# A change to a kernel

A Trainium2 kernel in raw Bass. Each change is traced through the code before it is run; then its result is given, and at the end why.

## The inputs

From the reference program:

~~~python
D_MODEL = 1024
BATCH = 1
SEQ = 1024
DEPTH = 1
MEM_LEN = 256
MLA_HEADS = 8
MLA_NOPE = 64
MLA_ROPE = 32
MLA_V = 64
MLA_Q_RANK = 256
MLA_KV_RANK = 128
FOX_HEADS = 8
FOX_HEAD_DIM = 64
MIX_WIDTH = MLA_HEADS * MLA_V + FOX_HEADS * FOX_HEAD_DIM
IN_COLS = MLA_Q_RANK + MLA_KV_RANK + MLA_ROPE + 3 * FOX_HEADS * FOX_HEAD_DIM + FOX_HEADS
X_HEADS = 4
X_HEAD_DIM = D_MODEL // X_HEADS
N_EXPERTS = 32
TOP_K = 4
D_EXPERT = D_MODEL
SWIGLU_LIMIT = 7.0
SWIGLU_ALPHA = 1.702
ROPE_THETA = 10000.0
Q_BLOCK = 128
EPS = 1e-6
kernel_name = "hymba_mla_fox_memxattn_moe"
_drawn_inputs = setup_inputs
def setup_inputs(seed: int = 0) -> dict:
    key = jax.random.key(seed)
    ks = jax.random.split(key, 32)
    f32 = jnp.float32
    L = DEPTH
    nrm = lambda k, shape, fan_in: jax.random.normal(k, shape, f32) * (fan_in ** -0.5)
    gain = lambda k, shape: 1.0 + 0.02 * jax.random.normal(k, shape, f32)
    small = lambda k, shape: 0.01 * jax.random.normal(k, shape, f32)
    return {
        "x": jax.random.normal(ks[0], (BATCH, SEQ, D_MODEL), f32),
        "mem": jax.random.normal(ks[1], (BATCH, MEM_LEN, D_MODEL), f32),
        "ln_mix": gain(ks[2], (L, D_MODEL)),
        "w_in": nrm(ks[3], (L, D_MODEL, IN_COLS), D_MODEL),
        "q_norm": gain(ks[4], (L, MLA_Q_RANK)),
        "w_q_up": nrm(ks[5], (L, MLA_Q_RANK, MLA_HEADS * (MLA_NOPE + MLA_ROPE)), MLA_Q_RANK),
        "kv_norm": gain(ks[6], (L, MLA_KV_RANK)),
        "w_kv_up": nrm(ks[7], (L, MLA_KV_RANK, MLA_HEADS * (MLA_NOPE + MLA_V)), MLA_KV_RANK),
        "b_forget": jax.random.uniform(ks[8], (L, FOX_HEADS), f32, minval=1.0, maxval=4.0),
        "g_out_mla": gain(ks[9], (L, MLA_HEADS * MLA_V)),
        "g_out_fox": gain(ks[10], (L, FOX_HEADS * FOX_HEAD_DIM)),
        "w_o": nrm(ks[11], (L, MIX_WIDTH, D_MODEL), MIX_WIDTH),
        "ln_cross": gain(ks[12], (L, D_MODEL)),
        "mem_norm": gain(ks[13], (L, D_MODEL)),
        "w_xq": nrm(ks[14], (L, D_MODEL, D_MODEL), D_MODEL),
        "w_mem_kv": nrm(ks[15], (L, D_MODEL, 2 * D_MODEL), D_MODEL),
        "w_xo": nrm(ks[16], (L, D_MODEL, D_MODEL), D_MODEL),
        "ln_ffn": gain(ks[17], (L, D_MODEL)),
        "w_router": nrm(ks[18], (L, D_MODEL, N_EXPERTS), D_MODEL),
        "b_router": small(ks[19], (L, N_EXPERTS)),
        "w_gate_up": nrm(ks[20], (L, N_EXPERTS, D_MODEL, 2 * D_EXPERT), D_MODEL),
        "b_gate_up": small(ks[21], (L, N_EXPERTS, 2 * D_EXPERT)),
        "w_down": nrm(ks[22], (L, N_EXPERTS, D_EXPERT, D_MODEL), D_EXPERT),
        "b_down": small(ks[23], (L, N_EXPERTS, D_MODEL)),
        "ln_final": gain(ks[24], (D_MODEL,)),
    }
def setup_inputs(seed=0):
    import zlib
    import numpy as np
    out = dict(_drawn_inputs(seed))
    spreads = {}
    factors = {'ln_cross': 5.987,
     'mem_norm': 4.406,
     'b_gate_up': 39.974,
     'b_down': 45.84,
     'ln_final': 8.115,
     'ln_ffn': 5.517,
     'b_router': 6.986}
    for name, (base, spread) in spreads.items():
        noise = np.random.default_rng([zlib.crc32(name.encode()), seed]).standard_normal(out[name].shape)
        drawn = base * np.exp(spread * noise) if base else spread * noise
        out[name] = __import__('jax').numpy.asarray(drawn.astype(out[name].dtype))
    for name, factor in factors.items():
        out[name] = (out[name] * factor).astype(out[name].dtype)
    return out
~~~

## The kernel

This version passes the check below. Parts that the changes do not touch are left out, as marked.

~~~python
from contextlib import ExitStack
import concourse.bass as bass
import numpy as np
from concourse import mybir
F32 = mybir.dt.float32
BF16 = mybir.dt.bfloat16
I32 = mybir.dt.int32
U32 = mybir.dt.uint32
ALU = mybir.AluOpType
ACT = mybir.ActivationFunctionType
AX = mybir.AxisListType.X
P = 128
EPS = 1e-6
MASKED = -1e30
class Handoff:
    def __init__(self, sem, name):
        self.full = sem(name + "_full")
        self.free = sem(name + "_free")
        self.base = 0
    def after(self, fills):
        later = object.__new__(Handoff)
        later.full, later.free, later.base = self.full, self.free, self.base + fills
# ... lines 23 to 26 left out
    S.T, S.D = x.shape[1:]
    S.NT, S.KD = S.T // P, S.D // P
    S.M = mem.shape[1]
    S.MT = S.M // P
    S.QR, S.KR, S.RO = 256, 128, 32
    S.H, S.DN, S.DV = 8, 64, 64
    S.DQ = S.DN + S.RO
    S.FW = S.H * S.DV
    S.LAT = S.QR + S.KR + S.RO + S.H
    S.IN = S.LAT + 3 * S.FW
    S.XH, S.XD = 4, S.D // 4
    S.E = w_router.shape[-1]
    S.TOP = 4
    S.CAP = 256
    S.MORE = S.T * S.TOP // (S.CAP + 1)
    S.ITEMS = S.E + S.MORE
    S.CLASSES = 6
    return S
def build(nc, S, a, out):
    T, D, NT, KD, H, FW, E, CAP = S.T, S.D, S.NT, S.KD, S.H, S.FW, S.E, S.CAP
    ctx = ExitStack()
    with ctx:
        def sem(name):
            return ctx.enter_context(nc.semaphore(name))
        base = (nc.sbuf_base + 63) // 64 * 64
# ... lines 52 to 60 left out
        keep = Region(0, 15)
        const = keep("const", [P, S.NCONST])
        ident, tri, mask = const[:, 0:P], const[:, P:2 * P], const[:, 2 * P:3 * P]
# ... lines 64 to 67 left out
        before_b = keep("before_b", [P, P], BF16)
        ones_b = keep("ones_b", [P, P], BF16)
        ones = keep("ones", [P, P])
        gains = keep("gains", [P, 4 * KD + 3 + KD])
        g_mix, g_cross, g_mem, g_ffn = (gains[:, k * KD:(k + 1) * KD] for k in range(4))
        g_lat, g_out = gains[:, 4 * KD:4 * KD + 3], gains[:, 4 * KD + 3:]
        bf_row = keep("bf_row", [P, H])
        br_row = keep("br_row", [P, E])
        key = keep("key", [P, NT, E])
        mv = keep("mv", [P, NT, 2], BF16)
# ... lines 78 to 85 stand in the diff
        spent_at = keep.at
        w_r_at = keep.at
        w_r = keep("w_r", [P, KD, E])
        ident_x, mask_x = (nc.alloc_sbuf_tensor_at(n, [P, P], BF16, offset=w_r_at + 2 * P * k)
                           for k, n in enumerate(("ident_x", "mask_x")))
        rn_t_at = keep.at
        rn_t = keep("rn_t", [P, KD, P])
        spent_end = keep.at
        lg = keep("lg", [P, NT, E])
        xscale = keep("xscale", [P, NT])
        cnt = keep("cnt", [P, E])
        bounds = keep("bounds", [P, S.CLASSES], I32)
        keep.at, keep_at = spent_at, keep.at
# ... lines 99 to 103 left out
        keep.at = keep_at
        h_res = Region(15, 47)("h_res", [P, NT, D])
# ... lines 106 to 204 left out
        part = r("part", [P, NT, E])
# ... lines 206 to 215 left out
        SLOTS = 6
        slots = [Region(95 + 16 * c, 111 + 16 * c)(f"slot{c}", [P, KD, 512]) for c in range(SLOTS)]
        r = Region(63, 95)
        act_t = r("act_t", [P, KD, CAP])
        y_t = r("y_t", [P, KD, CAP])
# ... lines 221 to 228 left out
        b_dn = r("b_dn", [P, E * KD])
        glu = [r(f"glu{b}", [P, CAP]) for b in range(2)]
        lin = [r(f"lin{b}", [P, CAP]) for b in range(2)]
        sig = [r(f"sig{b}", [P, CAP]) for b in range(2)]
# ... lines 233 to 236 left out
        sidx = r("sidx", [P, 4], I32)
        share = r("share", [P, 2])
        ov = r("ov", [P, 8, NQ])
# ... lines 240 to 250 stand in the diff
        def scratch(name, shape, dt=F32):
            return nc.dram_tensor(name, shape, dt, kind="Internal").ap()
        d_q = scratch("d_q", [H, S.DQ, T])
# ... lines 254 to 260 left out
        d_sum = scratch("d_sum", [T, D])
        d_gate = scratch("d_gate", [T * E, 1])
        bank = [ctx.enter_context(nc.psum_tensor(f"bank{b}", [P, 512], F32)) for b in range(4)]
        wide = [ctx.enter_context(nc.psum_tensor(f"wide{b}", [P, 1024], F32)) for b in range(2)]
# ... lines 265 to 269 left out
        pp2 = [wide[0][:, 0:512], wide[0][:, 512:1024]]
# ... lines 271 to 296 left out
        def b_groups():
            used, at_, plan, rows_ = [0, 0], 0, [], []
# ... lines 299 to 355 left out
        a_ss, a_rstd, a_lss, a_lrstd = sem("a_ss"), sem("a_rstd"), sem("a_lss"), sem("a_lrstd")
        a_xt, a_latn, a_latt = sem("a_xt"), sem("a_latn"), sem("a_latt")
        a_pu = [Handoff(sem, f"a_pu{b}") for b in range(2)]
        a_pc = Handoff(sem, "a_pc")
        a_fz, a_fl, a_logf = sem("a_fz"), sem("a_fl"), sem("a_logf")
        a_up, a_qk = sem("a_up"), sem("a_qk")
# ... lines 362 to 371 left out
        b_v, b_gain = sem("b_v"), sem("b_gain")
# ... lines 373 to 393 left out
        x_hnt, x_qx, x_h = sem("x_hnt"), sem("x_qx"), sem("x_h")
# ... lines 395 to 402 left out
        def x_use(kinds, kind, i):
# ... lines 404 to 407 left out
            first, second = (places.index((kind, u)) + 1 for u in (t, t + 1))
# ... lines 409 to 420 left out
        def further_blocks(eng, body, at_first, at_last, some=None):
            some = any_further(eng) if some is None else some
            with eng.If(some > 0):
                at_first()
                with eng.Fori(E, S.ITEMS) as i:
                    active = eng.value_load(items[0:1, 2, bass.ds(i, 1)], min_val=0, max_val=1)
                    with eng.If(active > 0):
                        body(i)
                barrier(eng, 5)
                at_last()
# ... lines 431 to 437 stand in the diff
        r_st = sem("r_st")
        r_rank = sem("r_rank")
# ... lines 440 to 444 left out
        e_left = sem("e_left")
        e_sidx, e_share = sem("e_sidx"), sem("e_share")
# ... lines 447 to 452 stand in the diff
        assert F_TILES[-1][1] == NT
        def apart(eng):
            eng.sem_inc(passed, 1)
# ... lines 456 to 459 left out
        def _(sp):
# ... lines 461 to 492 left out
            def store_qk(i):
# ... lines 494 to 499 left out
                sp.dma_start(d_k[:, S.DN:, now].rearrange("h d t -> d h t"),
                             st_kr[:, :].unsqueeze(1).to_broadcast([S.RO, H, P])).then_inc(a_st[KR_].free, 16)
# ... lines 502 to 536 left out
            def mix_store(h, hd, last=False):
                s = hd % 2
                sp.wait_ge(mix_full, mix_full_done + S.XH * h + hd + 1)
                sp.dma_start(d_vw[hd * S.M:(hd + 1) * S.M, bass.ds(h * MIX, MIX)].rearrange("(u m) n -> m u n", u=S.MT),
                             mix_out[last][s][:, :, :]).then_inc(mix_free[s], 16)
# ... lines 542 to 593 left out
                sp.dma_start(d_xn[t * P:(t + 1) * P, :], rn[:, t, :]).then_inc(r_st, 16)
            for t in range(NT):
                if t >= 2:
# ... lines 597 to 606 stand in the diff
            def expert_of(i):
                return sp.value_load(items[0:1, 0, bass.ds(i, 1)], min_val=0, max_val=E - 1)
            sp.wait_ge(r_st, 16 * NT)
            sp.wait_ge(r_chosen, LISTED)
            first = expert_of(0)
            load(slots[0][:, :, :], expert_part(0, first), e_w[0].full)
            sp.wait_ge(e_xg, 32)
# ... lines 614 to 622 stand in the diff
                    load(slots[c][:, :, :], expert_part(c, e), e_w[c].full)
            def sp_item(i):
                refill(i, expert_of(i))
            with sp.Fori(1, E) as i:
                sp_item(i)
            def rows_for_norm():
                for t in range(NT):
                    load(h_out[:, t, :], d_sum[t * P:(t + 1) * P, :], f_in[t])
            def normed_rows(first):
                for t in range(NT):
                    sp.wait_ge(f_o, first + t + 1)
# ... lines 634 to 644 left out
        def _(po):
# ... lines 646 to 659 left out
            po.tensor_copy(ident_b[:, :], ident).then_inc(init, 1)
# ... lines 661 to 664 left out
            po.tensor_tensor(before_b[:, :], tri, ident, ALU.subtract).then_inc(init, 1)
            po.wait_ge(a_ss, 1)
            power(mem_ss[:, 5:6], mem_ss[:, 4:5], D, 1).then_inc(a_rstd, 1)
            barrier(po, 1)
            def a_latent(i):
                po.wait_ge(a_lss, i + 1)
                apart(po)
                power(st_a[:, 6:7], st_a[:, 2:3], S.QR, 1)
                power(st_a[:, 7:8], st_a[:, 3:4], S.KR, 1).then_inc(a_lrstd, 1)
            def a_pre(i):
                po.wait_ge(a_ss, i + 1)
# ... lines 676 to 678 left out
                po.tensor_copy(rstd_a[:, bass.ds(i, 1)], st_a[:, 4:5]).then_inc(a_rstd, 1)
# ... lines 680 to 684 left out
            po.sem_inc(b_all.free, 1)
# ... lines 686 to 714 left out
            gain(W_O_FIRST, KD).then_inc(b_gain, 1)
# ... lines 716 to 723 left out
            po.sem_inc(x_row.free, 1)
# ... lines 725 to 735 left out
            def r_rows(i):
                po.wait_ge(x_h, i + 1)
# ... lines 738 to 763 left out
                        out=xg[:, hb, :], out_offset=None, in_=d_xn,
                        in_offset=bass.IndirectOffsetOnAxis(ap=gidx[:, hb:hb + 1], axis=0),
                        bounds_check=T - 1, oob_is_err=False).then_inc(e_xg, 16)
# ... lines 767 to 787 stand in the diff
                for hb in range(2):
                    po.indirect_dma_start(
                        out=share[:, hb:hb + 1], out_offset=None, in_=d_gate,
                        in_offset=bass.IndirectOffsetOnAxis(ap=sidx[:, 2 + hb:3 + hb], axis=0),
                        bounds_check=T * E - 1, oob_is_err=False).then_inc(e_share, 16)
            def scatter(i):
                po.wait_ge(e_y.full, i + 1)
                apart(po)
                for hb in range(2):
                    po.indirect_dma_start(
                        out=d_sum, out_offset=bass.IndirectOffsetOnAxis(ap=sidx[:, hb:hb + 1], axis=0),
                        in_=y_sb[:, hb, :], in_offset=None,
                        bounds_check=T - 1, oob_is_err=False, compute_op=ALU.add).then_inc(e_y.free, 16)
                po.wait_ge(e_y.free, 32 * (i + 1))
                po.sem_inc(e_left, 1)
            po.sem_inc(e_left, 1)
            gather(1)
            po.wait_ge(s_st, 16 * (NT + 1))
# ... lines 806 to 815 left out
            def norm_factors(first):
                for n, (t0, t1) in enumerate(F_TILES):
                    po.wait_ge(f_mean, f_mean_done + first + n + 1)
# ... lines 819 to 832 left out
            def put_last_rows():
# ... lines 834 to 838 left out
                po.sem_inc(e_left, 1)
# ... lines 840 to 846 left out
        def _(ac):
# ... lines 848 to 851 left out
            for t in range(S.MT):
                ac.wait_ge(m_rs, t + 1)
                ac.activation(mem_n[:, t, :], mem_sb[:, t, :], ACT.Copy, scale=mem_ss[:, 2 + t:3 + t]).then_inc(m_n, 1)
            ac.wait_ge(a_x.full, 16)
            ac.activation(wide[1][:, :], x_sb[:, :], ACT.Square, accum_out=mem_ss[:, 4:5])
            ac.drain().then_inc(a_ss, 1)
            ac.wait_ge(a_rstd, 1)
            ac.activation(x_sb[:, :], x_sb[:, :], ACT.Copy, scale=mem_ss[:, 5:6])
            ac.drain().then_inc(a_scaled, 1)
            ac.sem_inc(a_x.free, 1)
            barrier(ac, 1)
            for g in range(7):
                ac.sem_inc(a_st[g].free, A_STORES[g])
            for hd in (a_pc, *a_pu, *b_in, b_cneg, *b_s):
                ac.sem_inc(hd.free, 1)
            def a_pre(i):
                ac.wait_ge(a_x.full, 16 * (i + 1))
                ac.activation(sq_a[:, :], x_sb[:, :], ACT.Square, accum_out=st_a[:, 0:1])
                ac.drain().then_inc(a_ss, 1)
                ac.sem_inc(a_x.free, 1)
            def x_scaled(i):
                ac.wait_ge(a_rstd, i + 1)
# ... lines 874 to 876 left out
            def turned_out(gs, i):
                for g in gs:
# ... lines 879 to 881 left out
                    ac.activation(st_q[g][:, :, :], pt[b][0:top, :].rearrange("p (h t) -> p h t", h=4),
                                  ACT.Copy).then_inc(a_pt[b].free, 1)
                    ac.drain().then_inc(a_st[g].full, 1)
            def a_main(i, more):
                ac.wait_ge(a_fz, i + 1)
# ... lines 887 to 889 left out
                ac.drain().then_inc(a_lss, 1)
                ac.activation(fz[:, 2, :], fz[:, 1, :], ACT.Exp)
                ac.drain()
                ac.activation(fz[:, 3, :], fz[:, 2, :], ACT.Ln, bias=1.0).then_inc(a_fl, 1)
# ... lines 894 to 906 left out
                for g in range(2):
                    ac.wait_ge(a_pu[g].full, 2 * i + 1)
                    ac.activation(q_sb[:, hq * g:hq * (g + 1), :],
                                  bank_u(g)[:, 0:hq * S.DQ].rearrange("p (h c) -> p h c", h=hq),
                                  ACT.Copy, scale=-SCALE[0]).then_inc(a_pu[g].free, 1)
                ac.drain().then_inc(a_up, 1)
                ac.wait_ge(a_pu[0].full, 2 * i + 2)
                ac.wait_ge(a_st[KN].free, a_st_free(KN, i))
                ac.activation(st_kn.rearrange("p c t -> p (c t)"), bank_u(0), ACT.Copy).then_inc(a_pu[0].free, 1)
# ... lines 916 to 923 left out
                ac.activation(v_fox[:, bass.ds(i, 1), :].rearrange("p o c -> p (o c)"), pp[1][:, :],
                              ACT.Copy).then_inc(a_pp[1].free, 1)
# ... lines 926 to 943 left out
            def b_second(h, p, a_):
                y, i = B_PAIRS[p]
                if i >= 4:
                    b, k = B_PLAN[p][a_][1]
                    ac.wait_ge(b_pt[b].full, b_pt[b].base + B_PT[b] * h + k)
                    ac.activation(prob_t[0][a_][:, 4:i + 1, :].rearrange("p k t -> p (k t)"), pt[b][:, 0:(i - 3) * P],
                                  ACT.Copy).then_inc(b_pt[b].free, 1)
                    ac.drain().then_inc(b_pta, 1)
            def b_out(h, p):
# ... lines 953 to 955 left out
                ac.activation(o_t[:, bass.ds(h + y * HP, 1), i * P:(i + 1) * P].rearrange("p o t -> p (o t)"), pp[b][:, 0:P],
                              ACT.Copy).then_inc(b_po[b].free, 1)
# ... lines 958 to 980 left out
            for s in range(2):
                ac.sem_inc(mix_free[s], 16)
# ... lines 983 to 985 left out
            for hd in c_w:
                ac.sem_inc(hd.free, 1)
# ... lines 988 to 993 left out
            for hd in (x_s, *x_w):
                ac.sem_inc(hd.free, 1)
            def x_square(i):
                ac.wait_ge(x_h, i + 1)
# ... lines 998 to 1008 left out
            def x_queries(i):
                for g in range(2):
                    ac.wait_ge(x_pp[g].full, x_pp_use(g, i))
                    ac.activation(qx_t[:, 4 * g:4 * g + 4, :].rearrange("p k t -> p (k t)"), pp[g][:, :],
                                  ACT.Copy).then_inc(x_pp[g].free, 1)
                ac.drain().then_inc(x_qx, 1)
            def x_body(i, before, more=True):
                ac.wait_ge(x_nm, i + 1)
                apart(ac)
                for hh in range(S.XH):
                    e = ac.activation(px[:, hh, :], wide[0][:, hh * S.M:(hh + 1) * S.M], ACT.Exp,
                                      bias=st_x[:, 8 + hh:9 + hh], scale=xscale[:, bass.ds(i, 1)],
# ... lines 1021 to 1027 left out
                if before is not None:
                    r_rows(before)
# ... lines 1030 to 1034 left out
            x_body(NT - 1, NT - 2, False)
            x_square(NT - 1)
            r_rows(NT - 1)
# ... lines 1038 to 1058 stand in the diff
                for g in range(4):
                    b, k = g % 2, g // 2 + 1
                    ac.wait_ge(e_rows[b].full, rows_use(b, i, k, more_shares > 0))
                    hb, half_d = g // 2, g % 2
                    ac.activation(y_sb[:, hb, half_d * 512:(half_d + 1) * 512], wide[1][:, b * 512:(b + 1) * 512],
                                  ACT.Copy, scale=share[:, hb:hb + 1]).then_inc(e_rows[b].free, 1)
                ac.drain().then_inc(e_y.full, 1)
            def nothing_back():
                for b in range(2):
                    ac.wait_ge(e_rows[b].full, rows_use(b, -1, 2))
                    ac.sem_inc(e_rows[b].free, 1)
            def squares(tiles, use):
                for t in tiles:
# ... lines 1072 to 1078 stand in the diff
                    if m == 1 and before is not None:
                        rows_back(before)
                    if m == 1 and first:
                        nothing_back()
                    if last and m >= 6:
                        squares(((0, 1), (2, 3, 4, 5, 6, 7))[m - 6], 2)
                for m in range(KD):
                    b, k = (m // 2) % 2, m // 4 + 1
                    if m % 2 == 0:
                        ac.wait_ge(e_dn[b].full, 2 * i + k)
                    if last:
                        if m % 2 == 1:
                            ac.sem_inc(e_dn[b].free, 1)
# ... lines 1092 to 1118 stand in the diff
        def _(pe):
            def transposes(dst, srcs, idn):
                for j, s in enumerate(srcs):
                    m = pe.transpose(dst[0:s.shape[-1], j * P:j * P + s.shape[0]], s, idn)
                return m
            def product(dst, parts, n=None):
                n = n or len(parts)
                for k, (l, r_) in enumerate(parts):
# ... lines 1127 to 1132 left out
            for t in range(S.MT):
                pe.wait_ge(m_n, t + 1)
                for g in range(KD // 4):
                    b = n % 2
                    pe.wait_ge(m_pt[b].free, n // 2 + 1)
                    transposes(pt[b], [mem_n[:, t, (4 * g + j) * P:(4 * g + j + 1) * P] for j in range(4)],
                               ident).then_inc(m_pt[b].full, 1)
# ... lines 1140 to 1162 left out
            def turn(use, b, srcs):
                pe.wait_ge(a_pt[b].free, use)
                return transposes(pt[b], srcs, ident).then_inc(a_pt[b].full, 1)
# ... lines 1166 to 1182 left out
            def turn_queries(i):
                pe.wait_ge(a_qk, i + 1)
                for g in (Q0, Q1):
                    turn(a_st_use(g, i), A_ST[g][0], [q_sb[:, 4 * g + j, :] for j in range(4)])
            def a_tile(i, more):
                pe.wait_ge(a_xt, i + 1)
# ... lines 1189 to 1193 left out
                pe.wait_ge(a_latt, i + 1)
# ... lines 1195 to 1210 left out
                pe.wait_ge(a_logf, i + 1)
# ... lines 1212 to 1256 left out
            def turned(h, p, a_):
                i = B_PAIRS[p][1]
                pe.wait_ge(b_p[a_], NP * h + p + 1)
                for g, (b, k) in enumerate(B_PLAN[p][a_]):
                    pe.wait_ge(b_pt[b].free, b_pt[b].base + B_PT[b] * h + k)
                    transposes(pt[b], [prob[a_][:, j * P:(j + 1) * P] for j in range(4 * g, min(4 * g + 4, i + 1))],
                               ident).then_inc(b_pt[b].full, 1)
            def turned_sums(h, y):
# ... lines 1265 to 1267 left out
                transposes(pt[b], [rr[:, y * NP:(y + 1) * NP]], ident).then_inc(b_pt[b].full, 1)
# ... lines 1269 to 1334 left out
            def x_turn(i, kind):
                last = kind == "R" and isinstance(i, int) and i == NT - 1
# ... lines 1337 to 1369 left out
            def x_logits(i):
                pe.wait_ge(r_rnt, i + 1)
                pe.wait_ge(x_w[0].free, x_w_use(0, "L", i))
                product(wide[1][:, 0:E], [(rn_t[:, k, :], w_r[:, k, :]) for k in range(KD)]).then_inc(x_w[0].full, 1)
# ... lines 1374 to 1382 left out
            def x_body(i, before, done, ahead=2):
# ... lines 1384 to 1397 left out
                for g in range(2):
                    pe.wait_ge(x_pt[g].free, x_pt_use(g, "P", i))
                    transposes(pt[g], [px[:, c // S.MT, (c % S.MT) * P:(c % S.MT + 1) * P]
                                       for c in range(4 * g, 4 * g + 4)], ident).then_inc(x_pt[g].full, 1)
# ... lines 1402 to 1457 left out
            def rows_free(b, i, k, beyond=False):
                pe.wait_ge(e_rows[b].free, rows_use(b, i, k, beyond))
            def e_turn_out(i, groups=range(4), beyond=False):
                pe.wait_ge(e_yt, i + 2)
                for g in groups:
# ... lines 1463 to 1465 left out
                    transposes(wide[1][:, b * 512:(b + 1) * 512],
                               [y_t[:, 4 * hd + j, hb * P:(hb + 1) * P] for j in range(4)], ident)\
                        .then_inc(e_rows[b].full, 1)
            def no_second_rows():
                for b in range(2):
                    pe.sem_inc(e_rows[b].full, 1)
# ... lines 1472 to 1482 left out
            def down(i, m, w, k0=0, k1=KD, first=False):
# ... lines 1484 to 1490 left out
                if m % 2 == 1:
                    x.then_inc(e_dn[b].full, 1)
            def e_down_first(i, w):
                pe.wait_ge(e_w[4].full, 16 * (i + 1))
                for m in (0, 2):
                    pe.wait_ge(e_dn[m // 2].free, 2 * i + 1)
# ... lines 1497 to 1499 left out
            def e_down(i, ms, w):
                for m in ms:
                    if m == 4:
                        pe.wait_ge(e_w[5].full, 16 * (i + 1))
                    if m >= 4 and m % 2 == 0:
                        pe.wait_ge(e_dn[m // 2 % 2].free, 2 * i + 2)
                    down(i, m, w)
            def e_rows_down(i, turn_in):
                for hd in range(2):
                    pe.wait_ge(e_w[4 + hd].full, 16 * (i + 1))
                    rows_free(hd, i, 1)
# ... lines 1511 to 1526 stand in the diff
                return pe.value_load(items[0:1, 1, bass.ds(i, 1)], min_val=0, max_val=CAP)
            def whole(i, before, w, n_before, later, look_ahead=None):
# ... lines 1529 to 1531 left out
                if before is not None:
                    if_second(n_before, lambda: e_turn_out(before, (0, 1)), nothing)
                e_gate_up(i, 2, 3, w)
                if before is not None:
# ... lines 1536 to 1555 left out
            for c in range(S.CLASSES - 1):
                if c == 3:
                    e_index(0)
                below.append(pe.value_load(bounds[0:1, c:c + 1], min_val=0, max_val=E))
            below.append(E)
            pe.wait_ge(r_ex, 3)
# ... lines 1562 to 1570 stand in the diff
            assert E <= 2 ** LEVELS
            def item(w):
                i, n, n_before = pe.snap(at), pe.snap(held), pe.snap(held_before)
                later = pe.snap(held_later)
                def look_ahead():
                    pe.reg_mov(held_before, n)
                    pe.reg_mov(held, later)
# ... lines 1578 to 1583 stand in the diff
                with pe.Fori(0, 2):
                    with pe.If_lt(at, end):
                        if level == 1:
# ... lines 1587 to 1589 left out
            for c, w in enumerate(reversed(WIDTHS)):
                up_to(below[c], w, LEVELS)
            assert S.T * S.TOP <= E * P
# ... lines 1593 to 1597 left out
        def _(ve):
# ... lines 1599 to 1601 left out
            for hd in (*m_pt, *m_pp):
                ve.sem_inc(hd.free, 1)
# ... lines 1604 to 1629 left out
            def x_copies_a(i):
# ... lines 1631 to 1634 left out
                ve.drain().then_inc(a_xt, 1)
                ve.sem_inc(a_x.free, 1)
            def a_tile(i, more):
# ... lines 1638 to 1645 left out
                ve.drain().then_inc(a_fz, 1)
# ... lines 1647 to 1650 left out
                c1, s1 = ci.rearrange("p o c -> p (o c)"), si.rearrange("p o c -> p (o c)")
# ... lines 1652 to 1656 left out
                ve.wait_ge(a_lrstd, i + 1)
# ... lines 1658 to 1661 left out
                ve.wait_ge(a_fl, i + 1)
# ... lines 1663 to 1665 left out
                ve.drain().then_inc(a_logf, 1)
                ve.wait_ge(a_pt[0].full, a_pt[0].base + A_PT[0] * i + 2)
                scaled(lat_t[:, :, :], pt[0][:, 0:3 * P], g_lat, 3, P)
                ve.drain().then_inc(a_latt, 1)
# ... lines 1670 to 1672 left out
                ve.wait_ge(a_up, i + 1)
# ... lines 1674 to 1679 left out
                ve.drain().then_inc(a_qk, 1)
# ... lines 1681 to 1694 left out
            def row_low(h, p, a_):
# ... lines 1696 to 1699 left out
                if y == 0:
                    ve.tensor_reduce(low[:, n:n + 1], wide[a_][:, 0:L], AX, ALU.min)
                    ve.drain().then_inc(b_low, 1)
                    if p == NT - 1 and a_ == 1:
                        ve.sem_inc(b_in[0].free, 1)
                else:
# ... lines 1706 to 1712 left out
                    if p == NP - 1 and a_ == 1:
                        ve.sem_inc(b_in[1].free, 1)
                        ve.sem_inc(b_cneg.free, 1)
# ... lines 1716 to 1772 left out
            for n, (t, y) in enumerate(C_ITEMS):
# ... lines 1774 to 1777 left out
                for g in range(2):
                    src, hd, use = c_place(n, g)
                    at_ = h_res[:, t, g * 512:(g + 1) * 512]
# ... lines 1781 to 1787 left out
            def x_residual(i):
# ... lines 1789 to 1793 left out
                ve.drain().then_inc(x_h, 1)
            def r_copies(i):
# ... lines 1796 to 1800 left out
                if not (isinstance(i, int) and i == NT - 1):
                    ve.sem_inc(x_row.free, 1)
            def r_logits(i):
# ... lines 1804 to 1806 left out
                ve.scalar_tensor_tensor(out=lg_now[:, :], in0=wide[1][:, 0:E], scalar=rstd[:, bass.ds(RN + i, 1)],
                                        in1=br_row[:, :], op0=ALU.mult, op1=ALU.add).then_inc(x_w[0].free, 1)
# ... lines 1809 to 1877 left out
            ve.sem_inc(r_chosen, 1)
# ... lines 1879 to 1904 left out
            def expert_at(i):
                return ve.value_load(items[0:1, 0, bass.ds(i, 1)], min_val=0, max_val=E - 1)
# ... lines 1907 to 1932 left out
            first = expert_at(0)
            hots(0, first)
            indices(0, first)
            ve.tensor_copy(ixp[:, :], ixs[:, :])
            ve.wait_ge(r_ex, 2)
            ve.tensor_tensor(part[:, :, :], part[:, :, :], sel[:, :, :], ALU.mult)
            ve.drain()
            ve.tensor_reduce(part_sum[:, :], part[:, :, :], AX, ALU.add)
            ve.drain()
            ve.reciprocal(part_sum[:, :], part_sum[:, :])
# ... lines 1943 to 1949 stand in the diff
                for m in range(KD):
                    b = m % 2
                    ve.wait_ge(e_gu[b].full, e_gu[b].base + 4 * i + m // 2 + 1)
                    ve.tensor_scalar(glu[b][:, :], pp[b][:, 0:CAP], b_gu[:, bass.ds(e * 2 * KD + 2 * m, 1)], 7.0,
                                     ALU.add, ALU.min).then_inc(e_glu, 1)
                    ve.tensor_scalar(lin[b][:, :], pp[b][:, CAP:2 * CAP], b_gu[:, bass.ds(e * 2 * KD + 2 * m + 1, 1)],
                                     7.0, ALU.add, ALU.min).then_inc(e_gu[b].free, 1)
                    if m % 2 == 1:
                        ve.sem_inc(e_w[m // 2].free, 1)
                    ve.drain()
                    ve.tensor_scalar(lin[b][:, :], lin[b][:, :], -7.0, 1.0, ALU.max, ALU.add)
                    ve.drain()
                    ve.tensor_tensor(lin[b][:, :], lin[b][:, :], glu[b][:, :], ALU.mult)
                    ve.drain()
                    ve.wait_ge(e_sig, KD * i + m + 1)
# ... lines 1965 to 1973 stand in the diff
                        ve.drain().then_inc(e_sidx, 1)
                        ve.tensor_copy(ixp[:, :], ixs[:, :])
                        if last:
                            means(0, NT)
                ve.drain()
                if last:
                    x_copies(i + 1, (0, 1))
                else:
                    x_copies(i + 1)
                    hots(i + 2, nxt)
# ... lines 1984 to 1988 left out
            ve.wait_ge(ld["bias"], 32)
# ... lines 1990 to 2041 left out
            def norm(first, squared, between=None):
                for n, (t0, t1) in enumerate(F_TILES):
                    for t in range(t0, t1):
# ... lines 2045 to 2048 left out
                        ve.wait_ge(f_rstd, first + n + 1)
                        if between is not None:
                            between(t)
                        normed(h_out[:, t, :], h_out[:, t, :], rstd_f[:, t:t + 1])
            def completed(b):
# ... lines 2054 to 2059 stand in the diff
            def at_tile(t):
                if t == 3:
                    completed(0)
                elif t == NT - 1:
                    ve.wait_ge(r_ss, 2 * NT + 1)
                    ve.tensor_scalar(rstd_l[:, 0:1], sum_l[:, 0:1], 1.0 / D, EPS, ALU.mult, ALU.add)
# ... lines 2066 to 2077 left out
def kernel(**inputs):
# ... lines 2079 to 2083 left out
    S = shapes(v["x"], v["mem"], v["w_q_up"], v["w_router"], v["w_in"])
    C = _np.ascontiguousarray
# ... lines 2086 to 2088 left out
    const = [_np.eye(P), at[:, None] <= at[None, :], _np.where(at[:, None] < at[None, :], MASKED, 0.0),
             _np.tile(_np.arange(S.CAP), (P, 1)), at[:, None]]
    const = C(_np.concatenate([c.astype(_np.float32) for c in const], axis=1))
    S.NCONST = const.shape[1]
# ... lines 2093 to 2096 left out
    E, KD, D = S.E, S.KD, S.D
# ... lines 2098 to 2119 left out
~~~

## The check

Each version is built for the chip and then run in the instruction-level simulator with its race detector on. The run must end, and the outputs must be finite and agree with the reference within bounds. A version can fail by a data race, a semaphore race, a deadlock, NaN or inf, wrong values, a read of memory that it has not written, or a refusal by the build. The simulator fills memory that was never written with NaN and refuses most reads of bytes that still belong to an earlier tile.

## Change 1, to the kernel above

~~~diff
--- before.py
+++ after.py
@@ -78,8 +78,8 @@
         shift = keep("shift", [P, S.ITEMS + 2])
         items = keep("items", [P, 3, S.ITEMS + 2], I32)
         half = keep("half", [P, 16])
-        BP = 3 * S.E
-        b_rows = keep("b_rows", [BP, S.D], BF16)
+        TG = P // S.E
+        gates_t = keep("gates_t", [P, S.NT // TG, P])
         sums = keep("sums", [P, 32])
         rstd = keep("rstd", [P, 32])
         CN, XN, RN = 0, 16, 24
@@ -240,11 +240,10 @@
         h_out = Region(15, 47)("h_out", [P, NT, D])
         last_rows = Region(59, 63)("last_rows", [P, D])
         g_fin = r("g_fin", [P, D])
-        expert_b = r("expert_b", [BP, E], BF16)
-        this_b = r("this_b", [BP, P], BF16)
-        b_fp = nc.alloc_sbuf_tensor_at("b_fp", [BP, D], F32, offset=base + 71 * 1024)
-        b_mid = nc.alloc_sbuf_tensor_at("b_mid", [BP, D], BF16, offset=base + 75 * 1024)
-        b_thrice = nc.alloc_sbuf_tensor_at("b_thrice", [P, KD, BP], F32, offset=base + 75 * 1024)
+        b_rows = nc.alloc_sbuf_tensor_at("b_rows", [P, D], F32, offset=base + 71 * 1024)
+        b_often = nc.alloc_sbuf_tensor_at("b_often", [P, KD, P], F32, offset=base + 75 * 1024)
+        staged = [nc.alloc_sbuf_tensor_at(f"staged{n}", [P, 2, 512], F32, offset=base + at_ * 1024)
+                  for n, at_ in enumerate((79, 83, 59))]
         sum_f = r("sum_f", [P, NT])
         rstd_f = r("rstd_f", [P, NT])
         sum_l, rstd_l = r("sum_l", [P, 2]), r("rstd_l", [P, 2])
@@ -431,7 +430,12 @@
         def nothing():
             pass
         e_rows = [x_w[b].after((2 - b) * NT) for b in range(2)]
-        BIAS_ROWS = 2
+        BIAS_ROUNDS = [(u, n) for u in range(NT // TG) for n in range(2)]
+        bias_done = [(a_xt, NT), (a_latt, NT), (a_up, NT), (a_qk, NT)]
+        gates_turned, gates_in = (a_fz, NT), (a_lss, NT)
+        bias_taken = {"ve": (a_fl, NT), "ac": (a_logf, NT)}
+        bias_staged, bias_late, bias_rest = (a_lrstd, NT), (a_ss, NT), (a_rstd, NT)
+        assert TG == 4 and len(BIAS_ROUNDS) == 4
         r_ss, r_rstd, r_rnt, r_chosen, r_ex, r_rn = (
             sem("r_ss"), sem("r_rstd"), sem("r_rnt"), sem("r_chosen"), sem("r_ex"), sem("r_rn"))
         SELECTED, PLACED, LISTED = 1, 2, 3
@@ -447,6 +451,8 @@
         s_st, r_gate = sem("s_st"), sem("r_gate")
         e_dn = [Handoff(sem, f"e_dn{b}") for b in range(2)]
         e_xt, e_glu, e_sig, e_act, e_yt = sem("e_xt"), sem("e_glu"), sem("e_sig"), sem("e_act"), sem("e_yt")
+        def bias_bank(j):
+            return (pp2[j] if j < 2 else wide[1][:, (j - 2) * 512:(j - 1) * 512])[:, :]
         f_rstd, f_o, f_out = sem("f_rstd"), sem("f_o"), sem("f_out")
         f_mean, f_mean_done = a_latn, NT
         F_TILES = [(0, 2), (2, 6), (6, 8)]
@@ -597,10 +603,9 @@
                     store_rows(t - 2)
                 if t == NT - 1:
                     store_rows(NT - 2)
-                sp.wait_ge(x_h, t + 1)
                 if t == NT - 1:
+                    sp.wait_ge(x_h, t + 1)
                     store_rows(NT - 1)
-                sp.dma_start(d_sum[t * P:(t + 1) * P, :], h_res[:, t, :]).then_inc(s_st, 16)
             load(b_gu[:, :], a["b_gu"], ld["bias"])
             load(b_dn[:, :], a["b_dn"], ld["bias"])
             load(g_fin[:, :], a["ln_final"].partition_broadcast(P), ld["g_fin"])
@@ -614,9 +619,14 @@
             sp.wait_ge(r_gate, 1)
             sp.dma_start(d_gate.rearrange("(t p e) o -> p t (e o)", p=P, e=E), part[:, :, :]).then_inc(s_st, 16)
             load(slots[1][:, :, :], expert_part(1, first), e_w[1].full)
-            sp.wait_ge(s_st, 16 * (NT + 1))
+            sp.wait_ge(s_st, 16)
+            sp.wait_ge(gates_turned[0], gates_turned[1] + 1)
             for c in range(2, SLOTS):
                 load(slots[c][:, :, :], expert_part(c, first), e_w[c].full)
+            sp.wait_ge(bias_late[0], bias_late[1] + 3)
+            sp.wait_ge(bias_rest[0], bias_rest[1] + 1)
+            for t in range(NT):
+                sp.dma_start(d_sum[t * P:(t + 1) * P, :], h_res[:, t, :]).then_inc(s_st, 16)
             def refill(i, e):
                 for c in range(SLOTS):
                     sp.wait_ge(e_w[c].free, i)
@@ -767,21 +777,14 @@
             po.wait_ge(r_st, 16 * NT)
             po.wait_ge(r_ex, 1)
             gather(0)
-            po.wait_ge(r_ex, 4)
-            po.tensor_copy(b_rows[:, :], b_fp[:, :])
-            po.tensor_tensor(expert_b[:, :], const[0:BP, 0:E], const[0:BP, E:2 * E], ALU.add)
-            po.drain()
-            po.tensor_tensor(b_fp[:, :], b_fp[:, :], b_rows[:, :], ALU.subtract)
-            po.tensor_tensor(expert_b[:, :], expert_b[:, :], const[0:BP, 2 * E:3 * E], ALU.add)
-            po.drain()
-            po.tensor_copy(b_mid[:, :], b_fp[:, :])
-            po.drain()
-            po.tensor_copy(b_rows[E:2 * E, :], b_mid[E:2 * E, :])
-            po.drain()
-            po.tensor_tensor(b_fp[:, :], b_fp[:, :], b_mid[:, :], ALU.subtract)
-            po.drain()
-            po.tensor_copy(b_rows[2 * E:3 * E, :], b_fp[2 * E:3 * E, :])
-            po.drain().then_inc(b_gain, 1)
+            def late_bias(n):
+                u, c = BIAS_ROUNDS[n]
+                at_ = h_res[:, TG * u + 2:TG * u + 4, c * 512:(c + 1) * 512]
+                po.wait_ge(bias_staged[0], bias_staged[1] + n + 1)
+                po.tensor_tensor(at_, at_, staged[n][:, :, :], ALU.add)
+                po.drain().then_inc(bias_late[0], 1)
+            for n in range(3):
+                late_bias(n)
             def shares(i):
                 po.wait_ge(e_sidx, i + 1)
                 apart(po)
@@ -1038,21 +1041,28 @@
             for hb in range(2):
                 ac.activation(xg[:, hb, :], pcol.to_broadcast([P, D]), ACT.Copy, scale=0.0)
             ac.drain().then_inc(r_ex, 1)
-            for hd in e_dn:
-                ac.sem_inc(hd.free, 1)
             ac.sem_inc(e_yt, 1)
             ac.wait_ge(r_chosen, SELECTED)
             ac.activation(part[:, :, :], lg[:, :, :], ACT.Exp)
             ac.drain().then_inc(r_ex, 1)
             ac.wait_ge(ld["bias"], 32)
-            for g in range(3):
-                ac.activation(b_thrice[:, :, g * E:(g + 1) * E], b_dn.rearrange("p (e m) -> p m e", m=KD), ACT.Copy)
+            for g in range(TG):
+                ac.activation(b_often[:, :, g * E:(g + 1) * E], b_dn.rearrange("p (e m) -> p m e", m=KD), ACT.Copy)
             ac.drain().then_inc(r_ex, 1)
             for b in range(2):
                 ac.wait_ge(e_rows[b].full, e_rows[b].base + 1)
-                ac.activation(b_fp[:, b * 512:(b + 1) * 512], wide[1][0:BP, b * 512:(b + 1) * 512], ACT.Copy)\
+                ac.activation(b_rows[:, b * 512:(b + 1) * 512], wide[1][:, b * 512:(b + 1) * 512], ACT.Copy)\
                     .then_inc(e_rows[b].free, 1)
             ac.drain().then_inc(r_ex, 1)
+            ac.wait_ge(gates_turned[0], gates_turned[1] + 1)
+            ac.activation(gates_t.rearrange("p u t -> p (u t)"), wide[0][:, 0:NT // TG * P], ACT.Copy)
+            ac.drain().then_inc(gates_in[0], 1)
+            for n in range(3):
+                for j in range(2, TG):
+                    done, before = bias_done[j]
+                    ac.wait_ge(done, before + n + 1)
+                    ac.activation(staged[n][:, j - 2, :], bias_bank(j), ACT.Copy).then_inc(bias_taken["ac"][0], 1)
+                ac.drain().then_inc(bias_staged[0], 1)
             def rows_back(i, more_shares=0):
                 ac.wait_ge(e_left, i + 1)
                 ac.wait_ge(e_share, 32 * (i + 1) + more_shares)
@@ -1072,7 +1082,7 @@
                     ac.wait_ge(f_in[t], 16 * use)
                     ac.activation(y_sb[:, 1, :], h_out[:, t, :], ACT.Square, accum_out=sum_f[:, t:t + 1])
                     ac.drain().then_inc(r_ss, 1)
-            def step(i, e, before, first=False, last=False):
+            def step(i, before, first=False, last=False):
                 for m in range(KD):
                     ac.wait_ge(e_glu, KD * i + m + 1)
                     ac.activation(sig[m % 2][:, :], glu[m % 2][:, :], ACT.Sigmoid, scale=1.702).then_inc(e_sig, 1)
@@ -1092,27 +1102,24 @@
                         if m % 4 == 3:
                             ac.sem_inc(e_w[4 + m // 4].free, 1)
                         continue
-                    x = ac.activation(y_t[:, m, :], pp2[b][:, (m % 2) * CAP:(m % 2 + 1) * CAP], ACT.Identity,
-                                      bias=b_dn[:, bass.ds(e * KD + m, 1)])
+                    x = ac.activation(y_t[:, m, :], pp2[b][:, (m % 2) * CAP:(m % 2 + 1) * CAP], ACT.Copy)
                     if m % 2 == 1:
                         x.then_inc(e_dn[b].free, 1)
                     if m % 4 == 3:
                         ac.sem_inc(e_w[4 + m // 4].free, 1)
                 ac.drain().then_inc(e_yt, 1)
-            def expert_at(i):
-                return ac.value_load(items[0:1, 0, bass.ds(i, 1)], min_val=0, max_val=E - 1)
             ac.wait_ge(r_chosen, LISTED)
-            step(0, expert_at(0), None, True)
+            step(0, None, True)
             with ac.Fori(1, E - 1) as i:
-                step(i, expert_at(i), i - 1)
-            step(E - 1, expert_at(E - 1), E - 2, last=True)
+                step(i, i - 1)
+            step(E - 1, E - 2, last=True)
             for b in range(2):
                 ac.wait_ge(e_rows[b].free, rows_use(b, E - 1, 1) + 1)
                 ac.activation(y_sb[:, 1, b * 512:(b + 1) * 512], last_rows[:, b * 512:(b + 1) * 512], ACT.Square,
                               accum_out=sum_l[:, b:b + 1])
                 ac.drain().then_inc(r_ss, 1)
             def ac_further(i):
-                step(i, expert_at(i), None)
+                step(i, None)
                 rows_back(i, 16)
             further_blocks(ac, ac_further, lambda: ac.sem_inc(e_y.full, 1), lambda: squares(range(NT), 3))
         @block.tensor
@@ -1511,16 +1518,18 @@
                     for k in range(KD):
                         if hd == 0:
                             pe.wait_ge(e_act, KD * i + k + 1)
+                        if hd == 1 and k == KD - 1:
+                            break
                         x = pe.matmul(wide[1][:, hd * 512:(hd + 1) * 512], act_t[:, k, 0:P], slots[4 + hd][:, k, :],
-                                      start=k == 0, stop=False)
-                        if hd == 1 and k in (0, 1, KD - 1):
-                            x.then_inc(e_dn[k % (KD - 1)].full, 1)
-                    if hd == 0:
-                        pe.wait_ge(b_gain, BIAS_ROWS)
-                    for c0, c1, s in (((0, 512, e_rows[0].full),),
-                                      ((512, 768, e_dn[1].full), (768, 1024, e_rows[1].full)))[hd]:
-                        pe.matmul(wide[1][:, c0:c1], this_b[:, :], b_rows[:, c0:c1], start=False, stop=c1 % 512 == 0)\
-                            .then_inc(s, 1)
+                                      start=k == 0, stop=hd == 0 and k == KD - 1)
+                        if hd == 1 and k in (0, 1, KD - 2):
+                            x.then_inc(e_dn[k % (KD - 2)].full, 1)
+                        if hd == 0 and k == KD - 1:
+                            x.then_inc(e_rows[0].full, 1)
+                    if hd == 1:
+                        for c0, s in ((256, e_rows[1].full), (0, e_dn[1].full)):
+                            pe.matmul(wide[1][:, 512 + c0:768 + c0], act_t[:, KD - 1, 0:P], slots[5][:, KD - 1, c0:c0 + 256],
+                                      start=False, stop=c0 == 0).then_inc(s, 1)
                     if hd == 0:
                         turn_in()
             def rows_in(i):
@@ -1562,9 +1571,25 @@
             for b in range(2):
                 pe.wait_ge(e_rows[b].free, e_rows[b].base + 1)
                 for m in range(4 * b, 4 * b + 4):
-                    x = pe.transpose(wide[1][0:BP, m * P:(m + 1) * P],
-                                     b_thrice[:, m, :], ident)
+                    x = pe.transpose(wide[1][:, m * P:(m + 1) * P],
+                                     b_often[:, m, :], ident)
                 x.then_inc(e_rows[b].full, 1)
+            pe.wait_ge(r_gate, 1)
+            transposes(wide[0], [part[:, TG * u:TG * (u + 1), :].rearrange("p t e -> p (t e)") for u in range(NT // TG)],
+                       ident).then_inc(gates_turned[0], 1)
+            def bias_round(n):
+                u, c = BIAS_ROUNDS[n]
+                for j in range(TG):
+                    if n > 0:
+                        taken, before = bias_taken["ve" if j < 2 else "ac"]
+                        pe.wait_ge(taken, before + 2 * (n - 1) + j % 2 + 1)
+                    at_ = slice(j * E, (j + 1) * E)
+                    pe.matmul(bias_bank(j), gates_t[at_, u, :], b_rows[at_, c * 512:(c + 1) * 512], start=True, stop=True)\
+                        .then_inc(bias_done[j][0], 1)
+            pe.wait_ge(gates_in[0], gates_in[1] + 1)
+            pe.wait_ge(r_ex, 4)
+            for n in range(3):
+                bias_round(n)
             at = pe.alloc_register("item_at")
             pe.reg_mov(at, 0)
             LEVELS = 5
@@ -1578,6 +1603,7 @@
                     pe.reg_mov(held_later, rows_in(i + 2))
                 with pe.If_lt(at, 1):
                     e_turn_in(0, range(4))
+                    bias_round(3)
                 whole(i, i - 1, w, n_before, later, look_ahead)
                 pe.reg_mov(at, i + 1)
             def up_to(end, w, level):
@@ -1943,7 +1969,20 @@
             ve.drain()
             ve.tensor_tensor(part[:, :, :], part[:, :, :], part_sum[:, :].unsqueeze(2).to_broadcast([P, NT, E]), ALU.mult)
             ve.drain().then_inc(r_gate, 1)
+            def bias_added(n, js):
+                u, c = BIAS_ROUNDS[n]
+                for j in js:
+                    done, before = bias_done[j]
+                    at_ = h_res[:, TG * u + j, c * 512:(c + 1) * 512]
+                    ve.wait_ge(done, before + n + 1)
+                    ve.tensor_tensor(at_, at_, bias_bank(j), ALU.add).then_inc(bias_taken["ve"][0], 1)
+            for n in range(3):
+                bias_added(n, range(2))
             x_copies(0)
+            bias_added(3, range(TG))
+            ve.drain().then_inc(bias_rest[0], 1)
+            for hd in e_dn:
+                ve.sem_inc(hd.free, 1)
             hots(1, expert_at(1))
             def step(i, e, last=False):
                 follow, nxt = expert_at(i + 1), None if last else expert_at(i + 2)
@@ -1965,9 +2004,6 @@
                     ve.tensor_tensor(act_t[:, m, :], lin[b][:, :], sig[b][:, :], ALU.mult).then_inc(e_act, 1)
                     if m == 1:
                         indices(i + 1, follow)
-                    if m == 5:
-                        ve.wait_ge(b_gain, BIAS_ROWS)
-                        ve.tensor_copy(this_b[:, :], expert_b[:, bass.ds(e, 1)].to_broadcast([BP, P]))
                     if m == 6:
                         ve.wait_ge(e_left, i + 1)
                         ve.tensor_copy(sidx[:, :], ixp[:, :])
@@ -2054,6 +2090,8 @@
                 if b == 0:
                     ve.wait_ge(e_share, 32 * E + 16)
                 ve.wait_ge(e_rows[b].full, rows_use(b, E - 1, 1))
+                if b == 1:
+                    ve.wait_ge(e_dn[1].full, 2 * E)
                 cut = last_rows[:, b * 512:(b + 1) * 512]
                 ve.scalar_tensor_tensor(out=cut, in0=wide[1][:, b * 512:(b + 1) * 512], scalar=share[:, 0:1], in1=cut,
                                         op0=ALU.mult, op1=ALU.add).then_inc(e_rows[b].free, 1)
~~~

### Trace

1. The diff in order.
- `keep`: bf16 `b_rows` (2048 B) goes, `gates_t` [P,2,128] fp32 (1024 B) comes.
- Work buffers: `b_rows` fp32 at 71 KiB, `b_often` at 75, `staged` at 79, 83 and 59. `expert_b`, `this_b`, `b_fp`, `b_mid` and `b_thrice` go.
- Phase-A semaphores are reused above `NT`. `bias_bank(j)` names the four banks of `wide`.
- SP: the `d_sum` stores move after `bias_late` and `bias_rest`. Slots 2 to 5 wait for `gates_turned`.
- Pool: the bias split goes, `late_bias(0..2)` comes.
- ScalarE: four copies of the bias, `gates_t`, staging; the bias leaves `y_t`; `e_dn` seeding moves to VectorE.
- TensorE: `e_rows_down` loses its bias matmul and splits its last product; gate transposes and `bias_round` are added.
- VectorE: `bias_added`, the `e_dn` seeding, and one more wait in `completed`.

2. Do the numbers stay right? `b_often[:, m, 32g+e]` is `b_dn` for expert e, row block m. Its transpose puts bias e, columns 128m.., on partition 32g+e of `b_rows`. The gate transpose of `part[:, 4u:4u+4, :]` puts tile 4u+j, expert e on partition 32j+e. `bias_round` multiplies partitions 32j..32j+31 of both, giving sum_e gate*bias for tile 4u+j. `part` has by `r_gate` been masked by `sel` and normalised, so each chosen gate brings its bias once. Scattering share*(y+b) previously summed to the same. Further items are pieces of the same experts and `step` has no bias now, so nothing is counted twice.

3. Rounds are (0,0), (0,1), (1,0), (1,1). Round 0 adds tiles 0,1 on VectorE and 2,3 on Pool, columns 0:512. Round 2 does tiles 4 to 7 likewise. Round 3 adds tiles 4..7, columns 512:1024, all on VectorE. All 16 half tiles are covered.

4. Are the banks legal? j=0..3 start at partitions 0, 32, 64, 96. The Trainium skill's TensorE page permits row tiles at those starts, and its PSUM page warns against different row tiles in one bank together. Here each j owns a distinct bank. Each K=32 product has `start=True` and is alone in its bank. Operands share start partitions and fp32, and the output is 512 fp32. The gate transposes fill 256 columns of `wide[0]`; `gates_in` is awaited before round 0. `r_ex` 4 closes the `b_rows` copy out of `wide[1]`.

5. Bank reuse. At n=1, j=0 waits `a_fl` for 8+0+0+1=9 and j=1 for 10; VectorE has added two in round 0. j=2,3 wait `a_logf` for 9 and 10, given by ScalarE's staging. At n=3 the values are 13 and 14. VectorE's four round-3 increments reach 18 with no later waiter printed. Each done semaphore goes from 8 to 12.

6. Are the bases really 8? Pool makes one `a_lrstd` per tile; `a_xt`, `a_fz`, `a_logf`, `a_latt`, `a_up` and `a_qk` get one per tile. `a_ss` has the early increment for tile 0, and `a_pre(i)` waits `16*(i+1)` on `a_x.full`, which fits a first index of 1: total 8. `a_rstd` matches, since `x_scaled` waits i+1. The calling loops are left out; the printed indices fit.

7. Could startup deadlock? TensorE waits `r_gate`, which VectorE issues after `indices(0)`; TensorE's `e_index(0)` is ahead in its program. ScalarE supplies `r_ex` 3 and 4 and then `gates_in`. Rounds 0 to 2 need only VectorE adds and ScalarE staging. TensorE then does `e_turn_in(0)` and round 3; VectorE runs `x_copies(0)` and then round 3, the same order. Pool needs staging only, then frees `e_left`. SP has loaded slots 0 to 5 before waiting on `bias_late` 11 and `bias_rest` 9. Pool's wait for 144 on `s_st` follows one gate store and eight row stores. No cycle appears.

8. Is `part` overwritten by slots 2 to 5? SP awaits both the completed gate store (16) and `gates_turned` 9, so both readers have finished.

9. Does round 3 lose a bank? `wide[0]` is next written under `e_dn.free`, now seeded after VectorE's drain. For `wide[1]`, the `e_rows.free` increments here come from ScalarE, not from VectorE. The next direct use is `e_rows_down(0)`, whose first matmul waits `e_act` 1, issued after round 3 is drained. The alternative `e_turn_out(0)` needs `y_t`, hence the same. The turn-out for item -1 depends on `held_before`, whose start is left out; `nothing_back` expects no data there.

10. Split last product: for hd=1, k=0 and 6 raise `e_dn[0]`, k=1 and the final chunk raise `e_dn[1]`, two each. `e_rows[1].full` now comes before the chunk 512:768. Can a reader enter that bank early? ScalarE's `rows_back(before)` follows a step that awaited `e_dn[1].full` 2i+2 at m=6. `ac_further` does the same. `completed(1)` is VectorE's, and it adds `e_dn[1].full` >= 2E=64, the exact total. `e_w[5].free` also follows that wait, so the slot is not refilled early.

11. Aliases. `b_rows` at 71..75 and `b_often` at 75..79 lie in `y_t` (71..79). `y_t` is written first after an `e_dn.full`, behind round 3 in TensorE order, and the skill states that MATMULs complete in program order. `staged` at 79..87 and 59..63 share with buffers declared in left-out lines. If they share with `y_sb`, Pool's `late_bias` precedes its `e_left` increment, which `rows_back` awaits. If they share with the `x_copies` destination, nothing printed orders Pool's reads against it. The printed lines do not decide that; `last_rows` at 59 is first filled at the tail.

12. Is DRAM order intact? `h_res` stores follow both drains; VectorE's early adds precede its round-3 drain. Pool and VectorE touch different tiles in each round. Scatters still follow `s_st` 144. The removed per-tile `x_h` wait is covered by these later ones.

13. No certain fault is found. The riskiest new access is the read of bank 3 after the early `e_rows[1].full`, closed by `ve.wait_ge(e_dn[1].full, 2 * E)` and ScalarE's m=6 wait. The remaining doubt is the hidden owner of the `staged` bytes. The forecast is a pass.

Verdict before the run: it passes the check (chance of passing: 72 in 100).

### Result

The version passed the check. It also gave the right result on a Trainium2 chip.

## Why change 1 passed

A near version failed with a data race:

~~~text
RaceCondition: Single-core race (core 0)
WRITE(slot5_186) without proper synchronization with prior op READ(slot5_186) which is PE instruction #7112, but this WRITE is only synchronized with PE instructions through #7111. The current op is SDMA packets on HWDGE queue of SP (qSPDynamicHW) engines 0,1,2,3,4,5,6,7,8,9,10,11,12,13,14,15 (#287 on engine 0).
Prior Instruction I-8702 :  PE Matmult out=[dt.float32@wide1_set+768:[[1024, 128], [1, 256]]] in=[dt.float32@slot5_186_set+3840:[[4096, 128], [1, 256]], dt.float32@act_t_187_set+1792:[[2048, 128], [1, 128]]] start_tensor_calc=False stop_tensor_calc=True tile_size=(128, 128) tile_position=(0, 0)  update:S[x_w1_full]++1
[cut]
~~~

From that version to this one:

~~~diff
--- before.py
+++ after.py
@@ -1528,7 +1528,7 @@
                             x.then_inc(e_rows[0].full, 1)
                     if hd == 1:
-                        for c0, s in ((0, e_dn[1].full), (256, e_rows[1].full)):
+                        for c0, s in ((256, e_rows[1].full), (0, e_dn[1].full)):
                             pe.matmul(wide[1][:, 512 + c0:768 + c0], act_t[:, KD - 1, 0:P], slots[5][:, KD - 1, c0:c0 + 256],
-                                      start=False, stop=c0 > 0).then_inc(s, 1)
+                                      start=False, stop=c0 == 0).then_inc(s, 1)
                     if hd == 0:
                         turn_in()
@@ -2091,4 +2091,6 @@
                     ve.wait_ge(e_share, 32 * E + 16)
                 ve.wait_ge(e_rows[b].full, rows_use(b, E - 1, 1))
+                if b == 1:
+                    ve.wait_ge(e_dn[1].full, 2 * E)
                 cut = last_rows[:, b * 512:(b + 1) * 512]
                 ve.scalar_tensor_tensor(out=cut, in0=wide[1][:, b * 512:(b + 1) * 512], scalar=share[:, 0:1], in1=cut,
~~~

The easiest place to break is the split last product of `e_rows_down`, where two matmuls of 256 columns read row block KD - 1 of `slots[5]` and raise different semaphores. ScalarE frees that slot with `ac.sem_inc(e_w[4 + m // 4].free, 1)` at m = 7, having waited only for `e_dn[1].full` at 2i + 2 (m = 6). SP's `refill` then overwrites the slot. So the increment of `e_dn[1].full` must sit on the last reader: `for c0, s in ((256, e_rows[1].full), (0, e_dn[1].full))`.

In the near version the order was reversed. The message's prior read is `slot5_186_set+3840`, which is 7 * 512 + 256, into `wide1_set+768`, updating `x_w1_full`: the c0 = 256 chunk. The SP write was ordered only through #7111, one instruction earlier, likely the c0 = 0 chunk.

The old kernel's last two matmuls read `this_b` and `b_rows`, not the slot, so the early `e_dn[1].full` was harmless there.

The swap makes `e_rows[1].full` early for bank columns 0 to 255. ScalarE's `rows_back` comes after its `e_dn[1].full` wait. VectorE's `completed(1)` reads the whole bank and gets `ve.wait_ge(e_dn[1].full, 2 * E)`: 64, two per item over 32 items. The rule, that the release must follow the last read, comes from the code and the message.

The trace in hindsight. The forecast was right. Step 10 decided it: it found both the early `e_rows[1].full`, closed by the waits on `e_dn[1].full`, and the refill of slot 5. Its counts recompute: k = 0 and 6 raise `e_dn[0]`, k = 1 and the final chunk raise `e_dn[1]`, and 2E = 64. Step 13 names the bank read as the riskiest access; the near version broke on the slot, which step 10 gave one sentence. Step 6 rested on left-out calling loops, step 9 on the unprinted start of `held_before`, and step 11 on unprinted owners of the `staged` bytes. The pass with the race detector on settles these doubts for the simulator; the chip run gave the right result.

To carry over. When a change splits the last matmul into pieces that raise different semaphores, check which one releases the operand buffer and put it on the last piece. Then check that every reader of the whole output bank also waits for that last piece.
